# Start-up PE warm-up and first-tile ordering, paired gate-expansion batches in the mixed rounds, and a split final store

A Trainium2 kernel in raw Bass, reviewed for correctness before it was run.

## The reference

~~~python
import math, functools
import jax, jax.numpy as jnp
from jax import lax
import numpy as np
D_MODEL = 2048
BATCH = 1
SEQ = 256
DEPTH = 1
DEC_BATCH = 8
DEC_SEQ = 1
PAST_LEN = 2048
PAGE_SIZE = 128
CONV_WIDTH = D_MODEL // 2
RET_WIDTH = D_MODEL - CONV_WIDTH
RET_HEADS = 8
RET_HEAD_DIM = RET_WIDTH // RET_HEADS
CONV_K = 3
RET_CHUNK = 128
ROPE_BASE = 10000.0
IN_WIDTH = 3 * CONV_WIDTH + 4 * RET_WIDTH
PEER_HEADS = 8
PEER_NKEYS = 128
PEER_N = PEER_NKEYS * PEER_NKEYS
PEER_QDIM = 256
PEER_HALF = PEER_QDIM // 2
PEER_TOPK = 16
PEER_TOKEN_BLOCK = 128
EPS = 1e-6
GN_EPS = 1e-5
kernel_name = "hymba_conv_retention_peer_step"
def rmsnorm(x, g):
    xf = x.astype(jnp.float32)
    y = xf * lax.rsqrt(jnp.mean(xf * xf, axis=-1, keepdims=True) + EPS) * g.astype(jnp.float32)
    return y.astype(x.dtype)
def rotary(x, pos):
    half = x.shape[-1] // 2
    inv = ROPE_BASE ** (-jnp.arange(half, dtype=jnp.float32) / half)
    ang = pos.astype(jnp.float32)[:, None] * inv[None, :]
    cos = jnp.cos(ang)[None, :, None, :]
    sin = jnp.sin(ang)[None, :, None, :]
    x1, x2 = x[..., :half], x[..., half:]
    return jnp.concatenate([x1 * cos - x2 * sin, x1 * sin + x2 * cos], axis=-1)
def retention(q, k, v, s0):
    b, t, nh, d = q.shape
    c = math.gcd(t, RET_CHUNK)
    n = t // c
    log_g = jnp.log(1.0 - 2.0 ** (-5.0 - jnp.arange(nh, dtype=jnp.float32)))
    i = jnp.arange(c, dtype=jnp.float32)
    diff = i[:, None] - i[None, :]
    decay = jnp.where(diff[None] >= 0, jnp.exp(jnp.maximum(diff, 0.0)[None] * log_g[:, None, None]), 0.0)
    xi = jnp.exp((i[:, None] + 1.0) * log_g[None, :])
    zeta = jnp.exp((c - 1.0 - i[:, None]) * log_g[None, :])
    g_c = jnp.exp(c * log_g)
    def to_chunks(a):
        return a.reshape(b, n, c, nh, d).transpose(1, 0, 2, 3, 4)
    def step(s, blk):
        qc, kc, vc = blk
        sc = jnp.einsum('bnhd,bmhd->bhnm', qc, kc) * decay[None]
        o_in = jnp.einsum('bhnm,bmhe->bnhe', sc, vc)
        o_cross = jnp.einsum('bnhd,bhde->bnhe', qc, s) * xi[None, :, :, None]
        s_new = g_c[None, :, None, None] * s + jnp.einsum('bmhd,bmhe->bhde', kc * zeta[None, :, :, None], vc)
        return s_new, o_in + o_cross
    s_fin, out = lax.scan(step, s0, (to_chunks(q), to_chunks(k), to_chunks(v)))
    out = out.transpose(1, 0, 2, 3, 4).reshape(b, t, nh, d)
    return out, s_fin
def mixer(h, conv_buf, ret_state, pos, w_in, conv_w, ret_gn_g, ret_gn_b, w_out):
    b, t, _ = h.shape
    proj = jnp.einsum('btd,de->bte', h, w_in)
    cuts = [CONV_WIDTH, 2 * CONV_WIDTH, 3 * CONV_WIDTH,
            3 * CONV_WIDTH + RET_WIDTH, 3 * CONV_WIDTH + 2 * RET_WIDTH, 3 * CONV_WIDTH + 3 * RET_WIDTH]
    bg, cg, hc, q, k, v, g = jnp.split(proj, cuts, axis=-1)
    u = cg * hc
    full = jnp.concatenate([conv_buf.astype(u.dtype), u], axis=1)
    conv_out = sum([full[:, j:j + t] * conv_w[j] for j in range(CONV_K)])
    y_conv = bg * conv_out
    new_buf = full[:, t:]
    qh = rotary(q.reshape(b, t, RET_HEADS, RET_HEAD_DIM).astype(jnp.float32), pos)
    kh = rotary(k.reshape(b, t, RET_HEADS, RET_HEAD_DIM).astype(jnp.float32), pos) * (RET_HEAD_DIM ** -0.5)
    vh = v.reshape(b, t, RET_HEADS, RET_HEAD_DIM).astype(jnp.float32)
    o, s_new = retention(qh, kh, vh, ret_state.astype(jnp.float32))
    mu = jnp.mean(o, axis=-1, keepdims=True)
    var = jnp.mean(jnp.square(o - mu), axis=-1, keepdims=True)
    o = ((o - mu) * lax.rsqrt(var + GN_EPS)).reshape(b, t, RET_WIDTH)
    o = o * ret_gn_g.astype(jnp.float32) + ret_gn_b.astype(jnp.float32)
    y_ret = (jax.nn.silu(g.astype(jnp.float32)) * o).astype(h.dtype)
    y = jnp.concatenate([y_conv, y_ret], axis=-1)
    out = jnp.einsum('bte,ed->btd', y, w_out)
    return out, new_buf.astype(conv_buf.dtype), s_new.astype(ret_state.dtype)
def peer(h, w_q, sub_keys, u_tab, v_tab):
    b, t, d = h.shape
    nt = b * t
    blk = math.gcd(nt, PEER_TOKEN_BLOCK)
    xb_all = h.reshape(nt // blk, blk, d)
    def block(xb):
        q = jnp.einsum('td,de->te', xb, w_q).reshape(blk, PEER_HEADS, 2, PEER_HALF).astype(jnp.float32)
        sc = jnp.einsum('thcd,hckd->thck', q, sub_keys.astype(jnp.float32))
        v1, i1 = lax.top_k(sc[:, :, 0], PEER_TOPK)
        v2, i2 = lax.top_k(sc[:, :, 1], PEER_TOPK)
        cand = (v1[..., :, None] + v2[..., None, :]).reshape(blk, PEER_HEADS, PEER_TOPK * PEER_TOPK)
        cidx = (i1[..., :, None] * PEER_NKEYS + i2[..., None, :]).reshape(blk, PEER_HEADS, PEER_TOPK * PEER_TOPK)
        best, pos = lax.top_k(cand, PEER_TOPK)
        idx = jnp.take_along_axis(cidx, pos, axis=-1)
        gate = jax.nn.softmax(best, axis=-1)
        u = u_tab[idx]
        act = jax.nn.gelu(jnp.einsum('td,thkd->thk', xb, u).astype(jnp.float32), approximate=False)
        w = (gate * act).astype(xb.dtype)
        return jnp.einsum('thk,thkd->td', w, v_tab[idx])
    return lax.map(block, xb_all).reshape(b, t, d)
def trunk(x, conv_bufs, ret_states, pos, norm_mix_g, w_in, conv_w, ret_gn_g, ret_gn_b, w_out,
          norm_ffn_g, peer_w_q, peer_sub_keys, peer_u, peer_v, norm_final_g):
    new_conv, new_ret = [], []
    for l in range(DEPTH):
        mix, cb, rs = mixer(rmsnorm(x, norm_mix_g[l]), conv_bufs[l], ret_states[l], pos,
                            w_in[l], conv_w[l], ret_gn_g[l], ret_gn_b[l], w_out[l])
        x = x + mix
        x = x + peer(rmsnorm(x, norm_ffn_g[l]), peer_w_q[l], peer_sub_keys[l], peer_u[l], peer_v[l])
        new_conv.append(cb)
        new_ret.append(rs)
    return rmsnorm(x, norm_final_g), jnp.stack(new_conv), jnp.stack(new_ret)
def setup_inputs(seed: int = 0) -> dict:
    key = jax.random.key(seed)
    ks = jax.random.split(key, 16)
    f32 = jnp.float32
    nrm = lambda k, s, sc: jax.random.normal(k, s, f32) * sc
    return {
        'x_prompt': nrm(ks[0], (BATCH, SEQ, D_MODEL), 1.0),
        'x_sample': nrm(ks[1], (DEC_BATCH, DEC_SEQ, D_MODEL), 1.0),
        'state_conv': nrm(ks[2], (DEPTH, DEC_BATCH, CONV_K - 1, CONV_WIDTH), 1.0),
        'state_ret': nrm(ks[3], (DEPTH, DEC_BATCH, RET_HEADS, RET_HEAD_DIM, RET_HEAD_DIM), 1.0),
        'norm_mix_g': 1.0 + nrm(ks[4], (DEPTH, D_MODEL), 0.02),
        'w_in': nrm(ks[5], (DEPTH, D_MODEL, IN_WIDTH), D_MODEL ** -0.5),
        'conv_w': nrm(ks[6], (DEPTH, CONV_K, CONV_WIDTH), CONV_K ** -0.5),
        'ret_gn_g': 1.0 + nrm(ks[7], (DEPTH, RET_WIDTH), 0.02),
        'ret_gn_b': nrm(ks[8], (DEPTH, RET_WIDTH), 0.02),
        'w_out': nrm(ks[9], (DEPTH, D_MODEL, D_MODEL), D_MODEL ** -0.5),
        'norm_ffn_g': 1.0 + nrm(ks[10], (DEPTH, D_MODEL), 0.02),
        'peer_w_q': nrm(ks[11], (DEPTH, D_MODEL, PEER_HEADS * PEER_QDIM), D_MODEL ** -0.5),
        'peer_sub_keys': nrm(ks[12], (DEPTH, PEER_HEADS, 2, PEER_NKEYS, PEER_HALF), PEER_HALF ** -0.5),
        'peer_u': nrm(ks[13], (DEPTH, PEER_N, D_MODEL), D_MODEL ** -0.5),
        'peer_v': nrm(ks[14], (DEPTH, PEER_N, D_MODEL), PEER_HEADS ** -0.5),
        'norm_final_g': 1.0 + nrm(ks[15], (D_MODEL,), 0.02),
    }
def reference(x_prompt, x_sample, state_conv, state_ret, norm_mix_g, w_in, conv_w, ret_gn_g, ret_gn_b,
              w_out, norm_ffn_g, peer_w_q, peer_sub_keys, peer_u, peer_v, norm_final_g):
    weights = (norm_mix_g, w_in, conv_w, ret_gn_g, ret_gn_b, w_out, norm_ffn_g,
               peer_w_q, peer_sub_keys, peer_u, peer_v, norm_final_g)
    p_conv0 = jnp.zeros((DEPTH, BATCH, CONV_K - 1, CONV_WIDTH), state_conv.dtype)
    p_ret0 = jnp.zeros((DEPTH, BATCH, RET_HEADS, RET_HEAD_DIM, RET_HEAD_DIM), state_ret.dtype)
    pos_p = jnp.arange(SEQ, dtype=jnp.int32)
    y_prompt, prompt_state_conv, prompt_state_ret = trunk(x_prompt, p_conv0, p_ret0, pos_p, *weights)
    pos_s = PAST_LEN + jnp.arange(DEC_SEQ, dtype=jnp.int32)
    y_sample, sample_state_conv, sample_state_ret = trunk(x_sample, state_conv, state_ret, pos_s, *weights)
    return (y_prompt, y_sample, prompt_state_conv, prompt_state_ret, sample_state_conv, sample_state_ret)
_drawn_inputs = setup_inputs
def setup_inputs(seed=0):
    import zlib
    import numpy as np
    out = dict(_drawn_inputs(seed))
    spreads = {}
    factors = {'ret_gn_g': 11.877, 'ret_gn_b': 12.096, 'norm_final_g': 20.664, 'norm_ffn_g': 12.939}
    for name, (base, spread) in spreads.items():
        noise = np.random.default_rng([zlib.crc32(name.encode()), seed]).standard_normal(out[name].shape)
        drawn = base * np.exp(spread * noise) if base else spread * noise
        out[name] = __import__('jax').numpy.asarray(drawn.astype(out[name].dtype))
    for name, factor in factors.items():
        out[name] = (out[name] * factor).astype(out[name].dtype)
    return out
~~~

## The kernel before

This version passed the check below.

Parts that the change does not touch are left out, as marked.

~~~python
from contextlib import ExitStack, contextmanager
import numpy as np
import concourse.bass as bass
from concourse import mybir
F32 = mybir.dt.float32
F32R = mybir.dt.float32r
U32 = mybir.dt.uint32
BF16 = mybir.dt.bfloat16
ALU = mybir.AluOpType
ACT = mybir.ActivationFunctionType
AX = mybir.AxisListType
P = 128
D = 2048
NPROMPT, NSAMPLE = 256, 8
T = NPROMPT + NSAMPLE
CH = D // P
HEADS = 8
HD = 128
PAST = 2048
NK, TOPK = 128, 16
SETS = 2 * HEADS
PICKS = HEADS * TOPK
EPS, GN_EPS = 1e-6, 1e-5
HALF = 8
HCOLS = HALF * P
RING = 4
BANKS = 4
SQ_RING = 4
FINAL = ((0, 4), (4, 4), (8, 4), (12, 2), (14, 1), (15, 1))
GROUP = 8
GROUPS = NK // GROUP
SPAN = 64
GB = 8
BATCHES = T // GB
STAGED = 3
BLOCKS = BATCHES // STAGED
QUAD = 4
QUADS = SPAN // QUAD
PARTS = 3
LEAD = 7
MIXED = GROUPS - LEAD
assert GROUPS * GROUP == 2 * SPAN and BATCHES * GB == T and BLOCKS * STAGED == BATCHES and GROUP == 2 * QUAD
T_HEADS, T_CONV, T_OUT, T_Q = 4 * HEADS, 3 * HEADS, CH, SETS
W_CONV = T_HEADS
W_OUT = W_CONV + T_CONV
W_Q = W_OUT + T_OUT
W_U0 = W_Q + T_Q
W_MAIN = W_U0 + GROUP
TILES_ROUND = 2 * GROUP
TILES = W_MAIN + (GROUPS - 1) * TILES_ROUND + GROUP
OUTS_ROUND = GROUP + CH
C_LEAD = W_U0
C_MAIN = C_LEAD + LEAD * GROUP
C_TAIL = C_MAIN + MIXED * TILES_ROUND
assert C_TAIL + (GROUPS - MIXED) * GROUP == TILES
assert W_CONV == BANKS * HEADS and W_CONV % (2 * BANKS) == 0
FREED_U0 = (T_HEADS + T_CONV) // BANKS
FREED_MAIN = FREED_U0 + LEAD * GROUP // BANKS
FREED_TAIL = FREED_MAIN + MIXED * OUTS_ROUND // BANKS
CONST_LOADS = 7
LEAD_TILES = LEAD * GROUP
ROUTE_AT = 32
ROUTE = ((LEAD + 1) * GROUP - ROUTE_AT) * T
BATCH_AT = 31
LEAD_BATCHES, ROUND_BATCHES = {}, {}
def place_batches():
    n = 0
    for k in range(BATCH_AT, LEAD_TILES):
        many = min(1 + (k - BATCH_AT) % 2, BATCHES - n)
        LEAD_BATCHES[k] = tuple(range(n, n + many))
        n += many
    assert n == BATCHES
    for g in range(1, MIXED):
        for k in (1, 4, 6, 9, 12, 14):
            if n < 2 * BATCHES:
                ROUND_BATCHES[g, k] = (n,)
                n += 1
    assert n == 2 * BATCHES and max(ROUND_BATCHES)[0] < GROUPS // 2 - 1
place_batches()
EXP_AT = 15
TURN_AT = 27
RECTS = ((0, 1, 16), (1, 3, 8), (4, 4, 3), (8, 8, 1))
NCAND = sum(na * nb for _, na, nb in RECTS)
ROW_LENGTHS = [nb for _, na, nb in RECTS for _ in range(na)]
ROW_STARTS = [sum(ROW_LENGTHS[:a]) for a in range(TOPK)]
TOK = ((0, 128), (128, 128), (256, 8))
ROWS = ((P, slice(0, 2)), (NSAMPLE, slice(2, 3)))
CHUNK_ORDER = [HEADS * part + h for h in range(HEADS) for part in (5, 4, 3, 6)] + \
              [HEADS * part + j for j in range(HEADS) for part in (2, 1, 0)]
CONSTS = {}
def layout_consts():
# ... lines 92 to 98 left out
NCONST = layout_consts()
KEEP = CONSTS["cosq"][0]
# ... lines 101 to 146 left out
def build(nc, halves, xT, conv_state, ret_state, norm_mix, conv_w, gn_g, gn_b, norm_ffn, keysT, norm_fin,
          consts, out_yT, out_conv, out_pret, out_sret):
    with ExitStack() as ctx:
        def sb(name, shape, dt=F32, scope=ctx):
            return scope.enter_context(nc.sbuf_tensor(name, shape, dt))
        def sem(name):
            return ctx.enter_context(nc.semaphore(name))
# ... lines 154 to 225 left out
        values = nc.dram_tensor("values", (P, NSAMPLE), F32).ap()
        gates = nc.dram_tensor("gates", (2 * QUADS, P, BLOCKS, QUAD, STAGED * GB), F32).ap()
# ... lines 228 to 281 left out
        gate_rest = carve(1, T)
        bank = [ctx.enter_context(nc.psum_tensor(f"bank{b}", [P, 512], F32)) for b in range(8)]
        ones, ident, iota = (keep[:, CONSTS[n][0]:sum(CONSTS[n])] for n in ("ones", "ident", "iota"))
        def table(name):
            a, n = CONSTS[name]
            return tables[:, a - KEEP:a - KEEP + n]
        raw_full = [sem(f"raw_full{s}") for s in range(RING)]
        hi_done = sem("hi_done")
        lo_done = sem("lo_done")
        half_used = sem("half_used")
        bank_free = [sem(f"bank_free{b}") for b in range(BANKS)]
        keep_in = sem("keep_in")
        consts_in = sem("consts_in")
        gain_in = sem("gain_in")
        warm_set = sem("warm_set")
        xh_ready = sem("xh_ready")
        x2_ready = sem("x2_ready")
        x2h_ready = sem("x2h_ready")
        r_turned = sem("r_turned")
        r_tok_ready = sem("r_tok_ready")
        silu_done = sem("silu_done")
        x_in = [sem(f"x_in{c}") for c in range(4)]
        keys_in = sem("keys_in")
        sq_ready = sem("sq_ready")
        sq_used = sem("sq_used")
        sq_summed = sem("sq_summed")
        sum_done = sem("sum_done")
        ms_ready = sem("ms_ready")
        root_ready = sem("root_ready")
        norm_ready = sem("norm_ready")
        swap_ready = sem("swap_ready")
# ... lines 313 to 346 left out
        gate_exp = sem("gate_exp")
        picks_ready = sem("picks_ready")
        picks_turned = sem("picks_turned")
        gb_ready = sem("gb_ready")
        gb_used = sem("gb_used")
        gb_out = sem("gb_out")
        gates_stored = [sem(f"gates_stored{i}") for i in range(2)]
        first_gates = [sem(f"first_gates{i}") for i in range(2)]
        gates_in = [sem(f"gates_in{i}") for i in range(2)]
        gt_ready = sem("gt_ready")
        wh_ready = sem("wh_ready")
        w_ready = sem("w_ready")
        y_scaled = sem("y_scaled")
        y_out = sem("y_out")
        stored = sem("stored")
        conv_stored = sem("conv_stored")
        dve_step = sem("dve_step")
        block = ctx.enter_context(nc.Block())
        def steps_of(h):
            if not isinstance(h, int):
                return True, True, True
            return h < HEADS, 1 <= h <= HEADS, h >= 2
        def y_turn(c):
            return {HEADS - 1: HEADS, HEADS: HEADS - 1}.get(c, c)
        def loads_tiles(h):
            return not isinstance(h, int) or h <= HEADS
        def tokens_of(b):
            return bass.ds(b * GB, GB)
        def slot_of(g, k):
            return bass.ds((g % LEAD) * GROUP + k, 1)
        def stage_of(b):
            return b % 2 if b < BLOCKS else 0
        def stored_of(b, i):
            return sum(stage_of(n) == i for n in range(b))
        def wait_gates(eng, half):
            for i in range(2):
                eng.wait_ge(gates_stored[i], 16 * stored_of((half + 1) * BLOCKS, i))
        def expanded(buf):
            if buf is None:
                return wexp_hi, wexp_lo
            return xhi[:, buf * GROUP:(buf + 1) * GROUP], xlo[:, buf * GROUP:(buf + 1) * GROUP]
        def u_tile(g):
            return W_U0 if isinstance(g, int) and g == 0 else W_MAIN + (g - 1) * TILES_ROUND
        def v_tile(g):
            last = isinstance(g, int) and g == GROUPS - 1
            return W_MAIN + g * TILES_ROUND + (0 if last else GROUP)
        @block.sync
        def _(sp):
            def x_block(c):
                sp.dma_start(acc[:, 4 * c:4 * c + 4, :], xT[:, 4 * c:4 * c + 4, :]).then_inc(x_in[c], 16)
            def first_half(s):
                sp.dma_start(raw[:, s], halves[s]).then_inc(raw_full[s], 16)
            sp.dma_start(gains[:, 0, :], norm_mix).then_inc(gain_in, 16)
            x_block(0)
            first_half(0)
# ... lines 402 to 405 left out
            first_half(2)
            sp.dma_start(keep[:], consts[:, 0:KEEP]).then_inc(keep_in, 16)
            first_half(3)
            def fetch(n, at):
                for s in range(RING):
                    sp.wait_ge(lo_done, n + s - (RING - 1))
                    sp.dma_start(raw[:, s], halves[at + s]).then_inc(raw_full[s], 16)
            turns = 2 * GROUP // RING
            with sp.Fori(1, 2 * (C_LEAD + GROUP) // RING) as r:
                fetch(r * RING, r * RING)
            with sp.Fori(1, LEAD) as g:
                for i in range(turns):
                    fetch(2 * (C_LEAD + g * GROUP) + i * RING, 2 * u_tile(g) + i * RING)
            with sp.Fori(0, MIXED) as g:
                n = 2 * (C_MAIN + g * TILES_ROUND)
                for i in range(turns):
                    fetch(n + i * RING, 2 * u_tile(g + LEAD) + i * RING)
                for i in range(turns):
                    fetch(n + 2 * GROUP + i * RING, 2 * v_tile(g) + i * RING)
            with sp.Fori(MIXED, GROUPS - 1) as g:
                for i in range(turns):
                    fetch(2 * (C_TAIL + (g - MIXED) * GROUP) + i * RING, 2 * v_tile(g) + i * RING)
            g = GROUPS - 1
            for i in range(turns):
                fetch(2 * (C_TAIL + (g - MIXED) * GROUP) + i * RING, 2 * v_tile(g) + i * RING)
            for b, (c, n) in enumerate(FINAL):
                sp.wait_ge(y_out, b + 1)
                sp.dma_start(out_yT[:, c:c + n, :], acc[:, c:c + n, :]).then_inc(stored, 16)
            sp.wait_ge(stored, len(FINAL) * 16)
            sp.wait_ge(conv_stored, 16)
            sp.wait_ge(st_stored, 32 * HEADS)
        @block.gpsimd
        def _(pool):
            pool.wait_ge(x_in[3], 16)
            pool.dma_start(tables[:], consts[:, KEEP:NCONST]).then_inc(consts_in, 16)
            for i, g in ((1, norm_ffn), (2, norm_fin)):
                pool.dma_start(gains[:, i, :], g).then_inc(consts_in, 16)
            pool.dma_start(gn[:, 0, :], gn_g).then_inc(consts_in, 16)
            pool.dma_start(gn[:, 1, :], gn_b).then_inc(consts_in, 16)
            pool.dma_start(cw[:], conv_w).then_inc(consts_in, 16)
            pool.dma_start(sconv[:], conv_state).then_inc(consts_in, 16)
            sret = ret_state.rearrange("b h d e -> h d b e")
            sret_out = out_sret.rearrange("b h d e -> h d b e")
            pool.dma_start(s_old[:], sret[0]).then_inc(s_in, 16)
# ... lines 450 to 493 left out
        def _(act):
            def hi_half(r, off):
                s = off % RING
                act.wait_ge(raw_full[s], 16 * (r + off // RING + 1))
                if not (isinstance(r, int) and RING * r + off < RING):
                    act.wait_ge(half_used, RING * r + off - (RING - 1))
                nc.scalar.copy(whi[:, s], raw[:, s]).then_inc(hi_done, 1)
            def ahead(r, k):
                hi_half(r, 2 * k + 2)
                hi_half(r, 2 * k + 3)
            def tile_done(r, k):
                act.wait_ge(half_used, RING * r + 2 * k + 2)
            def squares_of(c, n, src):
                if not (isinstance(n, int) and n < CH + 2):
                    act.wait_ge(sq_used, n - 1)
                nc.scalar.activation(pair[:, c % 2], src, ACT.Square).then_inc(sq_ready, 1)
            def root(n):
                act.wait_ge(ms_ready, n - 1)
# ... lines 512 to 518 left out
            def state_parts(p):
                for sem_, of, need, done in ((snew_ready, s_new, 0, s_part1), (s_rest1, s_rest, 1, s_part2)):
                    for t in range(2):
                        act.wait_ge(sem_, 2 * p + t + 1)
                        some = slice(4 * t, 4 * t + 4)
                        nc.scalar.copy(s_parts[:, need, some], of[:, some]).then_inc(done, 1)
            def swap(k):
                nc.scalar.copy(swapped[0:64, k - 1], bank[k][64:128, 0:T])
# ... lines 527 to 541 left out
            def first_squares():
                hi_half(0, 2)
                hi_half(0, 3)
                for c in range(CH):
                    if c >= SQ_RING + 2:
                        act.wait_ge(sq_used, c - SQ_RING + 1)
                    place = squares[:, c % SQ_RING] if c > 1 else pair[:, c]
                    nc.scalar.activation(place, acc[:, c, :], ACT.Square).then_inc(sq_ready, 1)
                    if c == HALF - 1:
                        hi_half(0, 4)
# ... lines 552 to 629 left out
            def query_tiles(i):
                for k in range(4):
# ... lines 632 to 641 left out
                    act.wait_ge(x2_ready, i * 4 + k + 1)
                    nc.scalar.copy(xhi[:, bass.ds(i * 4 + k, 1), :], pair[:, k % 2].unsqueeze(1)).then_inc(x2h_ready, 1)
            query_tiles(0)
            with act.Fori(1, SETS // 4) as i:
# ... lines 646 to 677 left out
            def weigh_hi(g, j, freed, buf):
                for k in (2 * j, 2 * j + 1):
                    if k == 0:
                        act.wait_ge(half_used, freed)
                    act.wait_ge(gt_ready, g * GROUP + k + 1)
                    nc.scalar.copy(expanded(buf)[0][:, k:k + 1], hid[:, slot_of(g, k)]).then_inc(wh_ready, 1)
                if j % 2 and g + 1 < GROUPS:
                    fetch_gates(g + 1, j // 2)
            def rounds(g):
                r = C_MAIN // 2 + g * (TILES_ROUND // 2)
                for k in range(TILES_ROUND):
                    ahead(r, k)
                    for m in ROUND_BATCHES.get((g, k - 1), ()):
                        stage_out(m)
                    if k < QUAD:
                        weigh_hi(g, k, RING * r, None)
                    elif g == MIXED - 1 and GROUP <= k < GROUP + QUAD:
                        weigh_hi(g + 1, k - GROUP, RING * r + 2 * GROUP, 0)
                    if 0 < k <= GROUP:
# ... lines 697 to 704 left out
            for g in range(MIXED):
                rounds(g)
            for g in range(MIXED, GROUPS - 1):
                v_round(g, (g - MIXED) % 2)
            load_root(2)
            r = C_TAIL // 2 + (GROUPS - 1 - MIXED) * (GROUP // 2)
            for c in range(CH):
                if c % 2 == 0 and c // 2 < GROUP - 1:
                    ahead(r, c // 2)
                act.wait_ge(bank_free[c % BANKS],
                            FREED_TAIL + (GROUPS - 1 - MIXED) * (CH // BANKS) + c // BANKS + 1)
                squares_of(c, 2 * CH + c, acc[:, c, :])
                nc.scalar.activation(acc[:, c, :], acc[:, c, :], ACT.Identity, scale=gains[:, 2, c:c + 1])\
                    .then_inc(y_scaled, 1)
            root_of_sum(3)
        @block.tensor
        def _(pe):
            def half(r, off, out, mh, ml, start, stop, waits=()):
                s = off % RING
                pe.wait_ge(lo_done, RING * r + off + 1)
                for c in range(HALF):
                    for sem_, need in (waits[c] if c in waits else ()):
                        pe.wait_ge(sem_, need)
                    nc.tensor.matmul(out, whi[:, s, c], mh[c], start=start and c == 0, stop=False)
                    nc.tensor.matmul(out, whi[:, s, c], ml[c], start=False, stop=False)
                    mm = nc.tensor.matmul(out, wlo[:, s, c], mh[c], start=False, stop=stop and c == HALF - 1)
                mm.then_inc(half_used, 1)
            def out_free(o4, off):
                if o4 is None or isinstance(o4, int) and BANKS * o4 + off < BANKS:
                    return
                pe.wait_ge(bank_free[off % BANKS], o4 + off // BANKS)
            def tile(r, k, o4, off, hi_, lo_, waits=({}, {}), between=None):
                out_free(o4, off)
                b = bank[off % BANKS][:, 0:T]
                half(r, 2 * k, b, [hi_[:, c, :] for c in range(HALF)], [lo_[:, c, :] for c in range(HALF)],
                     True, False, waits[0])
                if between:
                    between()
                half(r, 2 * k + 1, b, [hi_[:, HALF + c, :] for c in range(HALF)],
                     [lo_[:, HALF + c, :] for c in range(HALF)], False, True, waits[1])
            def sum_over_partitions(n):
                if n == 1:
                    pe.wait_ge(keep_in, 16)
                pe.wait_ge(sq_used, n * CH - (n == 3))
                parts = {1: (pair[:, 0], pair[:, 1]), 2: (total,), 3: (total, pair[:, 1])}[n]
                for i, part in enumerate(parts):
                    if n == 3 and i:
                        pe.wait_ge(sq_ready, 3 * CH)
                    mm = nc.tensor.matmul(bank[7][:, 0:T], ones, part, start=i == 0, stop=i == len(parts) - 1)
                mm.then_inc(sum_done, 1)
            def norm_waits(base):
                return tuple({c: [(norm_ready, base + (s * HALF + c) // 2 + 1)] for c in range(0, HALF, 2)}
                             for s in range(2))
            def turn(p):
                pe.wait_ge(bank_free[0], p + 1)
                pe.wait_ge(rot_ready, 2 * p + 2)
                for t in range(2):
                    nc.tensor.transpose(bank[4][:, t * P:(t + 1) * P], vT[:, t * P:(t + 1) * P], ident)
                for t in range(2):
                    nc.tensor.transpose(bank[5][:, t * P:(t + 1) * P], kT[:, t * P:(t + 1) * P], ident)
                for t in range(2):
                    mm = nc.tensor.matmul(bank[6][:, t * P:(t + 1) * P], kT[:, t * P:(t + 1) * P],
                                          qT[:, t * P:(t + 1) * P], start=True, stop=True)
                mm.then_inc(turned, 1)
            def states(p):
                if not (isinstance(p, int) and p == 0):
# ... lines 771 to 773 left out
                for t in range(2):
                    mm = nc.tensor.matmul(bank[7][:, t * P:(t + 1) * P], k_tok[:, t], v_tok[:, t],
                                          start=True, stop=True)
                mm.then_inc(st_done, 1)
            def outputs(p):
                pe.wait_ge(s1_ready, p + 1)
                nc.tensor.matmul(bank[6][:, 0:P], v_tok[:, 0], scored[:, 0], start=True, stop=True)
                nc.tensor.matmul(bank[6][:, P:2 * P], v_tok[:, 1], scored[:, 1], start=True, stop=False)
                nc.tensor.matmul(bank[6][:, P:2 * P], state1[:], qx[:], start=False, stop=True)
                pe.wait_ge(q_parts_ready, p + 1)
                pe.wait_ge(s_parts_ready, 2 * p + 2)
                for b in range(NSAMPLE):
                    at = NPROMPT + PARTS * b
                    for n in range(PARTS):
                        mm = nc.tensor.matmul(bank[6][:, at:at + PARTS], s_parts[:, n, b], q_parts[:, b],
                                              start=n == 0, stop=n == PARTS - 1)
                mm.then_inc(o_done, 1)
            def mean(p):
                pe.wait_ge(o_ready, p + 1)
                pe.wait_ge(os_ready, p + 1)
                nc.tensor.matmul(bank[7][:, 0:T], ones, oT[:], start=True, stop=True).then_inc(mean_done, 1)
            def variance(p):
                pe.wait_ge(dsq_ready, p + 1)
                nc.tensor.matmul(bank[7][:, 0:T], ones, gnorm[:], start=True, stop=True).then_inc(var_done, 1)
            def head(h):
                r, first = h * 2, isinstance(h, int) and h == 0
                tiles, att, _ = steps_of(h)
                for k, part in enumerate((turn, states, outputs, mean)):
                    if att:
                        part(h - 1)
                    if tiles:
                        tile(r, k, h, k, xghi, xglo, norm_waits(0) if first and k == 0 else ({}, {}),
                             (lambda: sum_over_partitions(1)) if first and k == 2 else None)
                    elif loads_tiles(h):
                        tile(W_CONV // 2, k, W_CONV // BANKS, k, xghi, xglo)
                if att:
                    variance(h - 1)
            for h in range(2):
                head(h)
            with pe.Fori(2, HEADS) as h:
                head(h)
            head(HEADS)
            for k in range(BANKS, T_CONV):
                tile(W_CONV // 2, k, W_CONV // BANKS, k, xghi, xglo)
            def out_tiles(i):
                first = isinstance(i, int) and i == 0
                for k in range(4):
                    w = ({}, {})
                    if first and k == 0:
                        w = tuple({c: [(y_ready, y_turn(s * HALF + c) + 1)] for c in range(HALF)} for s in range(2))
                    if not first:
                        pe.wait_ge(x1_ready, i * 4 + k - 3)
                    tile(W_OUT // 2 + i * 2, k, FREED_U0 if first else None, k, xhi, xlo, w)
            out_tiles(0)
            with pe.Fori(1, CH // 4) as i:
                out_tiles(i)
            def score(j, b):
                pe.wait_ge(q_ready, j + 1)
                if not isinstance(j, int) or j >= 2:
                    pe.wait_ge(sc_ready, j - 1)
                for t, (t0, n) in enumerate(TOK):
                    mm = nc.tensor.matmul(bank[4 + b][0:n, t * NK:(t + 1) * NK], qs[:, b, t0:t0 + n],
                                          keys_sb[:, j, :], start=True, stop=True)
                mm.then_inc(sc_done, 1)
            def query_tiles(i):
                first = isinstance(i, int) and i == 0
                for k in range(4):
                    w = norm_waits(CH // 2) if first and k == 0 else ({}, {})
                    if first:
                        pe.wait_ge(x1_ready, CH - BANKS + k + 1)
                    else:
                        pe.wait_ge(q_ready, i * 4 + k - 3)
                    b = bank[k][:, 0:T]
# ... lines 847 to 851 left out
                    else:
                        if first and k == 1:
                            pe.wait_ge(x2_ready, 1)
                            for t, (t0, n) in enumerate(TOK):
                                mm = nc.tensor.matmul(bank[7][0:n, t:t + 1], rstd[:, t0:t0 + n], ident[:, 0:1],
                                                      start=True, stop=True)
                            mm.then_inc(r_turned, 1)
                            pe.wait_ge(keys_in, 32)
                        score(i * 4 + k - 1, (k - 1) % 2)
# ... lines 861 to 866 left out
            def batch(n, e):
# ... lines 868 to 870 left out
                for t in range(GB):
                    o = bank[4 + e][:, t * SPAN:(t + 1) * SPAN]
                    for part in range(PARTS):
                        mm = nc.tensor.matmul(o, onehot2[:, e, t], gated1[:, e, part, t],
                                              start=part == 0, stop=part == PARTS - 1)
                mm.then_inc(gb_used, 1)
            for k in range(GROUP):
                if k < BANKS:
# ... lines 879 to 894 left out
            for b, src in ((4, pick1), (5, pick2), (6, pgate)):
                for t, (t0, n) in enumerate(TOK):
                    flat = src[:, t].rearrange("p h k -> p (h k)")
                    mm = nc.tensor.transpose(bank[b][:, t0:t0 + n], flat[0:n], ident[0:n, 0:n])
            mm.then_inc(picks_turned, 1)
            for n in range(TURN_AT, LEAD_TILES):
                lead_tile(n // GROUP, n % GROUP)
                for m in LEAD_BATCHES.get(n, ()):
                    batch(m, m % 2)
            def v_tiles(r, k0, o4, off0, g, buf, hook):
                w_hi, w_lo = expanded(buf)
                for k in range(GROUP):
                    for s in range(2):
                        off = off0 + 2 * k + s
                        out_free(o4, off)
                        w = {0: [(w_ready, (g + 1) * GROUP)]} if k == 0 and s == 0 else {}
                        half(r, 2 * (k0 + k) + s, bank[off % BANKS][:, 0:T], [w_hi[:, c] for c in range(GROUP)],
                             [w_lo[:, c] for c in range(GROUP)], True, True, w)
                    hook(k0 + k)
            def rounds(g):
                r = C_MAIN // 2 + g * (TILES_ROUND // 2)
                o4 = FREED_MAIN + g * (OUTS_ROUND // BANKS)
                def hook(k):
                    for m in ROUND_BATCHES.get((g, k), ()):
                        batch(m, m % 2)
                for k in range(GROUP):
                    tile(r, k, o4, k, xhi, xlo)
                    hook(k)
                v_tiles(r, GROUP, o4, GROUP, g, None, hook)
            def v_round(g, buf):
                v_tiles(C_TAIL // 2 + (g - MIXED) * (GROUP // 2), 0, FREED_TAIL + (g - MIXED) * (CH // BANKS), 0, g, buf,
                        lambda k: None)
            for g in range(MIXED):
                rounds(g)
            for g in range(MIXED, GROUPS):
                v_round(g, (g - MIXED) % 2)
            sum_over_partitions(3)
        @block.vector
        def _(dve):
            v = nc.vector
            ch = Chain(dve, dve_step)
            v.memset(warm[:, 0:1], 1.0).then_inc(warm_set, 1)
            def lo_half(r, off):
                s = off % RING
                dve.wait_ge(hi_done, RING * r + off + 1)
                v.tensor_tensor(wlo[:, s], raw[:, s], whi[:, s].bitcast(F32), ALU.subtract).then_inc(lo_done, 1)
            def ahead(r, k):
                lo_half(r, 2 * k + 2)
                lo_half(r, 2 * k + 3)
            def tile_done(r, k):
                dve.wait_ge(half_used, RING * r + 2 * k + 2)
            def mean_square(scale, eps, src, need):
                for s_, n_ in need:
                    dve.wait_ge(s_, n_)
                v.tensor_scalar(meansq, src, scale, eps, ALU.mult, ALU.add).then_inc(ms_ready, 1)
            def reciprocal_root(n, out=rstd, mean=meansq, scale=1.0):
                dve.wait_ge(root_ready, n)
                ch.did(v.scalar_tensor_tensor(out=newton, in0=rstd, scalar=-0.5 * scale, in1=mean, op0=ALU.mult, op1=ALU.mult))
# ... lines 953 to 957 left out
            def times_gains_low(i, c):
                dve.wait_ge(xh_ready, i * CH + c + 1)
                ins = v.scalar_tensor_tensor(out=xglo[:, c, :], in0=acc[:, c, :], scalar=gains[:, i, c:c + 1],
                                             in1=xghi[:, c, :].bitcast(F32), op0=ALU.mult, op1=ALU.subtract)
                if c % 2:
                    ins.then_inc(norm_ready, 1)
            for c in range(CH):
# ... lines 965 to 967 left out
                if c == 11:
                    lo_half(0, 1)
            def add_square(c, n, of):
                dve.wait_ge(sq_ready, n + 1)
                if c == 0:
                    v.tensor_scalar(total, of, EPS * D / P, None, ALU.add).then_inc(sq_used, 1)
                else:
                    dve.wait_ge(sq_used, n)
                    v.tensor_tensor(total, total, of, ALU.add).then_inc(sq_used, 1)
            def first_norm():
                for c in range(2, CH, 2):
# ... lines 979 to 985 left out
                    else:
                        v.tensor_tensor(pair[:], pair[:], two, ALU.add).then_inc(sq_used, 2)
                    if c == HALF - 2:
                        lo_half(0, 4)
# ... lines 990 to 1062 left out
            def normed(p):
                reciprocal_root(p + 2)
                if not (isinstance(p, int) and p == 0):
                    dve.wait_ge(y_ready, y_turn(p) if isinstance(p, int) else p)
                ch.did(v.tensor_tensor(yv[:], dev[:], rstd, ALU.mult))
                ch.wait()
# ... lines 1069 to 1079 left out
            def gates_out(p):
                dve.wait_ge(half_used, RING * (p * 2) + 2 * BANKS)
                v.tensor_tensor(gate_raw[:], bank[3][:, 0:T], rx[:], ALU.mult).then_inc(bank_free[3], 1)
            def head(h):
# ... lines 1084 to 1122 left out
            def split_y(c):
# ... lines 1124 to 1126 left out
                v.tensor_tensor(xlo[:, bass.ds(c, 1), :], yv[:].unsqueeze(1),
                                xhi[:, bass.ds(c, 1), :].bitcast(F32), ALU.subtract).then_inc(y_ready, 1)
            for h in range(2):
                head(h)
# ... lines 1131 to 1184 left out
            for c in range(CH):
                ahead(W_OUT // 2, c)
                tile_done(W_OUT // 2, c)
                v.tensor_tensor(acc[:, c, :], bank[c % BANKS][:, 0:T], acc[:, c, :], ALU.add).then_inc(x1_ready, 1)
                if c:
                    add_square(c - 1, CH + c - 1, pair[:, (c - 1) % 2])
# ... lines 1191 to 1442 left out
            def weigh(g, j, buf):
                if j < QUAD:
                    for k in (2 * j, 2 * j + 1):
                        if k % QUAD == 0:
                            if g:
                                dve.wait_ge(gates_in[k // QUAD], 16 * g)
                            else:
                                dve.wait_ge(first_gates[k // QUAD], 16)
                        one = hid[:, slot_of(g, k)].rearrange("p a t -> p (a t)").rearrange("p (b t) -> p b t", b=BLOCKS)
                        v.tensor_tensor(one, one, here[:, k // QUAD, :, k % QUAD], ALU.mult).then_inc(gt_ready, 1)
                if 0 < j <= QUAD:
                    hi, lo = expanded(buf)
                    for k in (2 * j - 2, 2 * j - 1):
                        dve.wait_ge(wh_ready, g * GROUP + k + 1)
                        v.tensor_tensor(lo[:, k:k + 1], hid[:, slot_of(g, k)], hi[:, k:k + 1].bitcast(F32),
                                        ALU.subtract).then_inc(w_ready, 1)
            def add_out(r, k, off, j):
                dve.wait_ge(half_used, RING * r + 2 * k + j % 2 + 1)
                v.tensor_tensor(acc[:, j, :], bank[off % BANKS][:, 0:T], acc[:, j, :], ALU.add)\
                    .then_inc(bank_free[off % BANKS], 1)
            def add_tile(r, k):
                for j in (2 * (k - GROUP), 2 * (k - GROUP) + 1):
                    add_out(r, k, GROUP + j, j)
            def add_pair(r, k):
                for j in (2 * k, 2 * k + 1):
                    add_out(r, k, j, j)
            def rounds(g):
                r = C_MAIN // 2 + g * (TILES_ROUND // 2)
                if g == 0 or g >= LEAD:
                    hidden(FREED_MAIN + g * (OUTS_ROUND // BANKS))
                for k in range(TILES_ROUND):
                    ahead(r, k)
                    if k < GROUP:
                        weigh(g, k, None)
                    else:
                        if g == MIXED - 1:
                            weigh(g + 1, k - GROUP, 0)
                        if k > GROUP:
                            add_tile(r, k - 1)
                    for m in ROUND_BATCHES.get((g, k + 1), ()):
                        batch_in(m)
                add_tile(r, TILES_ROUND - 1)
            def v_round(g, buf):
                r = C_TAIL // 2 + (g - MIXED) * (GROUP // 2)
                if g == MIXED:
                    hidden(FREED_TAIL)
                for k in range(GROUP):
                    ahead(r, k)
                    weigh(g + 1, k, 1 - buf)
                    if k:
                        add_pair(r, k - 1)
                add_pair(r, GROUP - 1)
            for g in range(MIXED):
                rounds(g)
            for g in range(MIXED, GROUPS - 1):
                v_round(g, (g - MIXED) % 2)
            r = C_TAIL // 2 + (GROUPS - 1 - MIXED) * (GROUP // 2)
            for k in range(GROUP):
                if k < GROUP - 1:
                    ahead(r, k)
                for j in (2 * k, 2 * k + 1):
                    add_out(r, k, j, j)
                    if j:
                        add_square(j - 1, 2 * CH + j - 1, pair[:, (j - 1) % 2])
            reciprocal_root(HEADS + 3, rstd, bank[7][:, 0:T], 1.0 / D)
            dve.wait_ge(y_scaled, CH)
            for c, n in FINAL:
                part = acc[:, c:c + n, :]
                v.tensor_tensor(part, part, rstd.unsqueeze(1).to_broadcast([P, n, T]), ALU.mult).then_inc(y_out, 1)
def kernel(x_prompt, x_sample, state_conv, state_ret, norm_mix_g, w_in, conv_w, ret_gn_g, ret_gn_b, w_out,
           norm_ffn_g, peer_w_q, peer_sub_keys, peer_u, peer_v, norm_final_g):
    import concourse.bacc as bacc
    from concourse.bass_utils import run_bass_kernel_spmd
    a = np.asarray
    f = np.float32
    def tiles_of(w, order):
        n_in, n_out = w.shape
        return w.reshape(n_in // P, P, n_out // P, P)[order].transpose(2, 1, 0, 3)
# ... lines 1521 to 1524 left out
    vv = a(peer_v)[0].reshape(GROUPS, GROUP, P, GROUP, 2, P).transpose(0, 3, 2, 4, 1, 5)
    halves = np.empty((2 * TILES, P, HALF, P), f)
    def put(tile, block):
        n = block.shape[0]
        halves[2 * tile:2 * (tile + n)].reshape(n, 2, P, HALF, P)[:] = \
            block.reshape(n, P, 2, HALF, P).transpose(0, 2, 1, 3, 4)
    put(0, win[CHUNK_ORDER])
    put(W_OUT, wout)
# ... lines 1533 to 1558 left out
    args = [nc.dram_tensor(n, x.shape, F32, kind="ExternalInput").ap() for n, x in arrays.items()]
    outs = (("yT", (P, CH, T)), ("conv_new", (P, HEADS, 2 + 2 * NSAMPLE)), ("ret_prompt", (HEADS, HD, HD)),
            ("ret_sample", (NSAMPLE, HEADS, HD, HD)))
    args += [nc.dram_tensor(n, s, F32, kind="ExternalOutput").ap() for n, s in outs]
# ... lines 1563 to 1571 left out
~~~

## The change

The change trims idle time at both ends of the kernel and in the mixed rounds. At the start, PE runs matmuls on a zeroed tile until data arrives, and the first two weight tiles use the high parts before the low parts are ready. In the mixed rounds, gate-expansion batches are still prepared singly on DVE, but PE and ACT take them in pairs. At the end, the last square sum moves ahead of the last output add, and the output is stored in growing pieces from two DMA queues.

~~~diff
--- before.py
+++ after.py
@@ -25,9 +25,10 @@
 HCOLS = HALF * P
 RING = 4
 BANKS = 4
 SQ_RING = 4
-FINAL = ((0, 4), (4, 4), (8, 4), (12, 2), (14, 1), (15, 1))
+FINAL = ((0, 1), (1, 1), (2, 2), (4, 4), (8, 4), (12, 4))
+IDLE_MATMULS = 46
 GROUP = 8
 GROUPS = NK // GROUP
 SPAN = 64
 GB = 8
@@ -62,8 +63,9 @@
 ROUTE_AT = 32
 ROUTE = ((LEAD + 1) * GROUP - ROUTE_AT) * T
 BATCH_AT = 31
 LEAD_BATCHES, ROUND_BATCHES = {}, {}
+ROUND_PREPARED = {}
 def place_batches():
     n = 0
     for k in range(BATCH_AT, LEAD_TILES):
         many = min(1 + (k - BATCH_AT) % 2, BATCHES - n)
@@ -72,9 +74,13 @@
     assert n == BATCHES
     for g in range(1, MIXED):
         for k in (1, 4, 6, 9, 12, 14):
             if n < 2 * BATCHES:
-                ROUND_BATCHES[g, k] = (n,)
+                ROUND_PREPARED[g, k] = (n,)
+                if n % 2 == BATCHES % 2 and n + 1 < 2 * BATCHES:
+                    first = n
+                else:
+                    ROUND_BATCHES[g, k] = tuple(range(first, n + 1))
                 n += 1
     assert n == 2 * BATCHES and max(ROUND_BATCHES)[0] < GROUPS // 2 - 1
 place_batches()
 EXP_AT = 15
@@ -293,8 +299,9 @@
         keep_in = sem("keep_in")
         consts_in = sem("consts_in")
         gain_in = sem("gain_in")
         warm_set = sem("warm_set")
+        zeros_set = sem("zeros_set")
         xh_ready = sem("xh_ready")
         x2_ready = sem("x2_ready")
         x2h_ready = sem("x2h_ready")
         r_turned = sem("r_turned")
@@ -358,8 +365,9 @@
         w_ready = sem("w_ready")
         y_scaled = sem("y_scaled")
         y_out = sem("y_out")
         stored = sem("stored")
+        stored2 = sem("stored2")
         conv_stored = sem("conv_stored")
         dve_step = sem("dve_step")
         block = ctx.enter_context(nc.Block())
         def steps_of(h):
@@ -427,12 +435,14 @@
                     fetch(2 * (C_TAIL + (g - MIXED) * GROUP) + i * RING, 2 * v_tile(g) + i * RING)
             g = GROUPS - 1
             for i in range(turns):
                 fetch(2 * (C_TAIL + (g - MIXED) * GROUP) + i * RING, 2 * v_tile(g) + i * RING)
-            for b, (c, n) in enumerate(FINAL):
+            for b in range(0, len(FINAL), 2):
+                c, n = FINAL[b]
                 sp.wait_ge(y_out, b + 1)
                 sp.dma_start(out_yT[:, c:c + n, :], acc[:, c:c + n, :]).then_inc(stored, 16)
-            sp.wait_ge(stored, len(FINAL) * 16)
+            sp.wait_ge(stored, 16 * len(range(0, len(FINAL), 2)))
+            sp.wait_ge(stored2, 16 * len(range(1, len(FINAL), 2)))
             sp.wait_ge(conv_stored, 16)
             sp.wait_ge(st_stored, 32 * HEADS)
         @block.gpsimd
         def _(pool):
@@ -716,8 +726,12 @@
                 squares_of(c, 2 * CH + c, acc[:, c, :])
                 nc.scalar.activation(acc[:, c, :], acc[:, c, :], ACT.Identity, scale=gains[:, 2, c:c + 1])\
                     .then_inc(y_scaled, 1)
             root_of_sum(3)
+            for b in range(1, len(FINAL), 2):
+                c, n = FINAL[b]
+                act.wait_ge(y_out, b + 1)
+                act.dma_start(out_yT[:, c:c + n, :], acc[:, c:c + n, :]).then_inc(stored2, 16)
         @block.tensor
         def _(pe):
             def half(r, off, out, mh, ml, start, stop, waits=()):
                 s = off % RING
@@ -728,8 +742,31 @@
                     nc.tensor.matmul(out, whi[:, s, c], mh[c], start=start and c == 0, stop=False)
                     nc.tensor.matmul(out, whi[:, s, c], ml[c], start=False, stop=False)
                     mm = nc.tensor.matmul(out, wlo[:, s, c], mh[c], start=False, stop=stop and c == HALF - 1)
                 mm.then_inc(half_used, 1)
+            def half_low_last(r, off, out, mh, ml, start, stop, waits):
+                s = off % RING
+                pe.wait_ge(hi_done, RING * r + off + 1)
+                for c in range(HALF):
+                    for sem_, need in (waits[c] if c in waits else ()):
+                        pe.wait_ge(sem_, need)
+                    nc.tensor.matmul(out, whi[:, s, c], mh[c], start=start and c == 0, stop=False)
+                    nc.tensor.matmul(out, whi[:, s, c], ml[c], start=False, stop=False)
+                pe.wait_ge(lo_done, RING * r + off + 1)
+                for c in range(HALF):
+                    mm = nc.tensor.matmul(out, wlo[:, s, c], mh[c], start=False, stop=stop and c == HALF - 1)
+                mm.then_inc(half_used, 1)
+            def first_tile():
+                hs = [[x[:, n * HALF + c, :] for c in range(HALF)] for n in range(2) for x in (xghi, xglo)]
+                waits = norm_waits(0)
+                b = bank[0][:, 0:T]
+                half(0, 0, b, hs[0], hs[1], True, False, waits[0])
+                half_low_last(0, 1, b, hs[2], hs[3], False, True, waits[1])
+            def second_tile():
+                hs = [[x[:, n * HALF + c, :] for c in range(HALF)] for n in range(2) for x in (xghi, xglo)]
+                b = bank[1][:, 0:T]
+                half_low_last(0, 2, b, hs[0], hs[1], True, False, {})
+                half(0, 3, b, hs[2], hs[3], False, True)
             def out_free(o4, off):
                 if o4 is None or isinstance(o4, int) and BANKS * o4 + off < BANKS:
                     return
                 pe.wait_ge(bank_free[off % BANKS], o4 + off // BANKS)
@@ -800,15 +837,21 @@
                 tiles, att, _ = steps_of(h)
                 for k, part in enumerate((turn, states, outputs, mean)):
                     if att:
                         part(h - 1)
-                    if tiles:
-                        tile(r, k, h, k, xghi, xglo, norm_waits(0) if first and k == 0 else ({}, {}),
-                             (lambda: sum_over_partitions(1)) if first and k == 2 else None)
+                    if first and k == 0:
+                        first_tile()
+                    elif first and k == 1:
+                        second_tile()
+                    elif tiles:
+                        tile(r, k, h, k, xghi, xglo, between=(lambda: sum_over_partitions(1)) if first and k == 2 else None)
                     elif loads_tiles(h):
                         tile(W_CONV // 2, k, W_CONV // BANKS, k, xghi, xglo)
                 if att:
                     variance(h - 1)
+            pe.wait_ge(zeros_set, 1)
+            for _ in range(IDLE_MATMULS):
+                nc.tensor.matmul(bank[7][:, 0:T], xhi[:, 0, 0:P], xhi[:, 0], start=True, stop=True)
             for h in range(2):
                 head(h)
             with pe.Fori(2, HEADS) as h:
                 head(h)
@@ -933,8 +976,9 @@
         def _(dve):
             v = nc.vector
             ch = Chain(dve, dve_step)
             v.memset(warm[:, 0:1], 1.0).then_inc(warm_set, 1)
+            v.memset(xhi[:, 0].bitcast(F32), 0.0).then_inc(zeros_set, 1)
             def lo_half(r, off):
                 s = off % RING
                 dve.wait_ge(hi_done, RING * r + off + 1)
                 v.tensor_tensor(wlo[:, s], raw[:, s], whi[:, s].bitcast(F32), ALU.subtract).then_inc(lo_done, 1)
@@ -1478,9 +1522,9 @@
                         if g == MIXED - 1:
                             weigh(g + 1, k - GROUP, 0)
                         if k > GROUP:
                             add_tile(r, k - 1)
-                    for m in ROUND_BATCHES.get((g, k + 1), ()):
+                    for m in ROUND_PREPARED.get((g, k + 1), ()):
                         batch_in(m)
                 add_tile(r, TILES_ROUND - 1)
             def v_round(g, buf):
                 r = C_TAIL // 2 + (g - MIXED) * (GROUP // 2)
@@ -1500,10 +1544,12 @@
             for k in range(GROUP):
                 if k < GROUP - 1:
                     ahead(r, k)
                 for j in (2 * k, 2 * k + 1):
+                    if j == CH - 1:
+                        add_square(j - 1, 2 * CH + j - 1, pair[:, (j - 1) % 2])
                     add_out(r, k, j, j)
-                    if j:
+                    if 0 < j < CH - 1:
                         add_square(j - 1, 2 * CH + j - 1, pair[:, (j - 1) % 2])
             reciprocal_root(HEADS + 3, rstd, bank[7][:, 0:T], 1.0 / D)
             dve.wait_ge(y_scaled, CH)
             for c, n in FINAL:
~~~

## The check

The check is the build for the chip, then a run in the instruction-level simulator with its race detector on. The run must end, and the outputs must be finite and agree with the reference within bounds. The ways it can end:

A. it passes
B. a data race: two accesses to the same memory (SBUF, PSUM or DRAM) that nothing orders, a PSUM bank conflict among them
C. a semaphore race: a wait that different increments can meet, or an increment or clear that is not ordered with a wait and can change what the wait sees
D. deadlock or hang: instructions wait on each other for ever, whether the build finds the cycle, the simulator stops, or the run times out
E. NaN or inf turns up in an output or on the way
F. wrong values: finite, but they differ from the reference by more than the check allows
G. a read of memory that was never written or still holds another tile's data, or an access out of bounds
H. the build refuses the kernel: no space, an operand or instruction that the hardware rules do not allow, or a check of the builder such as low-precision accumulation
I. the chip stops the program with an error

## The review, before the run

**Batch schedule (least trusted).** `T = 264` and `GB = 8` give `BATCHES = 33`, so the second half covers n = 33..65, an odd count.

An odd n sets `first = n` only if `n + 1 < 2 * BATCHES`. Every other n stores `tuple(range(first, n + 1))`. Six batches per round place 63, 64 and 65 in g = 6 at k = 1, 4 and 6:
- n = 63: `first = 63`.
- n = 64: `ROUND_BATCHES[6, 4] = (63, 64)`.
- n = 65: 66 < 66 is false, so the else branch runs with `first` still 63. `ROUND_BATCHES[6, 6] = (63, 64, 65)`.

PE therefore runs `batch(63)` and `batch(64)` twice, and ACT runs `stage_out(63)` and `stage_out(64)` twice. DVE follows `ROUND_PREPARED` and prepares each once. The assertions check only n and the largest round, so the build accepts this.

**What orders the repeated batch 63.** It uses e = 1: `onehot2[:, 1]`, `gated1[:, 1]` and bank 5. DVE's `batch_in(65)` writes the same operand slot in trip 5, after `ahead(r, 5)`. The hidden wait for the slot is presumably on `gb_used` and is met by the first run of 63.

PE reaches the repeat in `hook(6)`, after tile 6. Tile 6 needs `lo_done` for offsets 12 and 13, which come from `ahead(r, 5)`, before `batch_in(65)`. A `gb_ready` wait for index 63 was met long before. So DVE's write and PE's second read of slot 1 are unordered.

**Bank 5.** ACT first reads batch 63's result in trip 5. PE's repeated write needs only the older `gb_out` count, if the hidden wait goes by n. Tile 6 depends on ACT's `ahead(r, 5)`, which precedes that `stage_out`, so nothing makes the read finish first.

In trip 7, `ahead(r, 7)` needs at most `half_used >= RING*r + 14`, which is the end of tile 6 and precedes the repeats. The second `stage_out(63)` then finds its count met and may read bank 5 while PE writes it. The Trainium skill, "PSUM — Partial Sum Buffer", says the hardware does not arbitrate such accesses.

If DVE wins, batch 63's staging slot also receives batch 65's gates. The missing order is the earlier complaint. Extra increments on `>=` waits cause no hang.

**Other pairs.** Rounds 1 to 5 start on odd n, so pairs land at k = 4, 9 and 14. Their operands are prepared at DVE trips 0/3, 5/8 and 11/13. Each pair uses both slots and both banks once. Safe.

**Start-up matmuls.** `zeros_set` orders the memset before 46 reads of `xhi[:, 0]`. Later `xhi` writers should follow `half_used` from later PE work. Bank 7 is next written by PE itself in `sum_over_partitions(1)`. Remaining doubts are an alias of `xhi` in the hidden allocation and acceptance of an F32 memset feeding an F32R matmul.

**First two tiles.** `half_low_last` waits `hi_done` before `whi` and `lo_done` before `wlo`. `hs[0..3]` are high/low of half 0, then high/low of half 1. Offsets 0–3 match the old `tile` calls. The second tile needs no norm waits because the first took them all. The `start` and `stop` flags span one group per bank, and each half increments `half_used` once.

**Tail.** `add_square(14)` now precedes `add_out(15)`. Its square needs output 14, already released, and the `sq_used` count of `add_square(12)`, earlier on DVE, but not output 15, so there is no cycle. `sq_used` still reaches 3·CH − 1 for `sum_over_partitions(3)`.

**Final stores.** `FINAL` covers 1+1+2+4+4+4 = 16 chunks without overlap. SP stores pieces 0, 2 and 4 and ACT stores 1, 3 and 5. Each waits `y_out >= b + 1`. SP waits for 48 on both `stored` and `stored2`. Safe.

**Numerics.** The first two tiles only reorder additions. The stale range alone threatens values.

Chances: A 5%, B 82%, C 3%, D 2%, E 1%, F 3%, G 1%, H 3%, I 0%.

Forecast: B.

## The result

The version failed with a data race.

~~~text
RaceCondition: Single-core race (core 0)
READ(gated1) without proper synchronization with prior op WRITE(gated1) which is DVE instruction #2040, but this READ is only synchronized with DVE instructions through #2037.
Prior Instruction I-25251 : DVE TensorTensor wait:S[dve_step]>=404 out=[dt.bfloat16@gated1_set+1536:[[3072, 128], [1, 512]]] in=[dt.bfloat16@onehot1_set:[[512, 128], [1, 512]], dt.bfloat16@stats_set+512:[[1584, 128], [2, 8], [0, 32], [1, 2]]] op=AluOpType.mult 
Current Instruction I-16837 :  PE Matmult wait:S[gb_out]>=62 out=[dt.float32@bank5_set:[[512, 128], [1, 64]]] in=[dt.bfloat16@gated1_set+1536:[[3072, 128], [1, 64]], dt.bfloat16@onehot2_set+1024:[[2048, 128], [1, 128]]] start_tensor_calc=True stop_tensor_calc=False tile_size=(128, 128) tile_position=(0, 0) 
~~~

## The repair

A later version passed the same check. Against the failing version:

~~~diff
--- before.py
+++ after.py
@@ -70,22 +70,21 @@
     for k in range(BATCH_AT, LEAD_TILES):
         many = min(1 + (k - BATCH_AT) % 2, BATCHES - n)
         LEAD_BATCHES[k] = tuple(range(n, n + many))
         n += many
     assert n == BATCHES
     for g in range(1, MIXED):
         for k in (1, 4, 6, 9, 12, 14):
             if n < 2 * BATCHES:
                 ROUND_PREPARED[g, k] = (n,)
-                if n % 2 == BATCHES % 2 and n + 1 < 2 * BATCHES:
-                    first = n
-                else:
-                    ROUND_BATCHES[g, k] = tuple(range(first, n + 1))
+                odd = (n - BATCHES) % 2
+                if odd or n + 1 == 2 * BATCHES:
+                    ROUND_BATCHES[g, k] = tuple(range(n - odd, n + 1))
                 n += 1
     assert n == 2 * BATCHES and max(ROUND_BATCHES)[0] < GROUPS // 2 - 1
 place_batches()
 EXP_AT = 15
 TURN_AT = 27
 RECTS = ((0, 1, 16), (1, 3, 8), (4, 4, 3), (8, 8, 1))
 NCAND = sum(na * nb for _, na, nb in RECTS)
 ROW_LENGTHS = [nb for _, na, nb in RECTS for _ in range(na)]
 ROW_STARTS = [sum(ROW_LENGTHS[:a]) for a in range(TOPK)]
~~~

## Why

The fault is in `place_batches()`. The old test lets a batch open a pair only `if n % 2 == BATCHES % 2 and n + 1 < 2 * BATCHES:`. Every other batch closes one with `ROUND_BATCHES[g, k] = tuple(range(first, n + 1))`.

With `BATCHES` = 33, this loop places n = 33 to 65, an odd number of batches. Six fit in each round, so g = 6 receives the last three:
- n = 63 at k = 1 sets `first = 63`.
- n = 64 at k = 4 stores (63, 64).
- n = 65 at k = 6 has the parity of an opener, but 66 < 66 is false. It falls into the else branch with `first` still 63 and stores (63, 64, 65).

PE and ACT both follow `ROUND_BATCHES`, so each is told to handle 63 and 64 twice. DVE follows `ROUND_PREPARED` and prepares each batch once.

Batches 63 and 65 share slot 1, because `batch(m, m % 2)` picks the slot. DVE reaches `batch_in(65)` in trip k = 5 of round 6, after `ahead(r, 5)`. PE reaches the repeated `batch(63, 1)` in `hook(6)`. The first run of 63 had already raised `gb_used`, which presumably frees the slot. Tile 6 needs `lo_done` only for offsets 12 and 13, which `ahead(r, 5)` supplies before `batch_in(65)` begins. Nothing in the printed code therefore places the repeated reads before or after DVE's new writes.

The message fits this by its offsets:
- One slot of `gated1` is PARTS × GB × SPAN = 3 × 8 × 64 = 1536 elements, so `gated1_set+1536` is slot 1, part 0.
- The DVE write `[1, 512]` there is all eight tokens of that part.
- The read has `onehot2_set+1024` and `bank5_set`, with `start_tensor_calc=True stop_tensor_calc=False`. That is e = 1, t = 0, part 0.
- `gb_out` >= 62 equals n − 1 for n = 63, if the hidden wait follows that form.

The write is called the prior one, so in the simulator DVE's write to part 0 of the slot came before the repeat's read of it.

The repair replaces the carried variable with `odd = (n - BATCHES) % 2`. It closes a group with `if odd or n + 1 == 2 * BATCHES:` and stores `tuple(range(n - odd, n + 1))`. For n = 65, `odd` is 0 and the group is (65,). Every earlier pair comes out as before, (63, 64) included, so the only effect is that 63 and 64 leave the last group. This is a cure: each batch is consumed once, and no wait is added or widened. All the altered lines belong to it.

The warm-up matmuls, the reordered first tiles, the tail and the split stores are the same in the repaired version, which passed. They had no part in the failure.

The bodies of `batch_in` and `stage_out` and the waits of `batch` are left out above. The evidence therefore does not settle what DVE #2037 is, or whether a bank 5 conflict or wrong gates would have followed.

## On a chip

It would probably do harm. The Trainium skill, "Trainium Architecture — The Big Picture", says the engines run in parallel and that unsynced access to the same memory is a real hazard, so the repeated matmuls could take batch 65's operands or a mixture of both. By the code, wrong gates would follow if ACT's second `stage_out(63)` stored that result, but its body is left out and no run on a chip is shown.

## The review in hindsight

The review was right in letter and cause. The deciding step was running the placement to its end with real numbers: "66 < 66 is false, so the else branch runs with `first` still 63." It then set `ROUND_PREPARED` against `ROUND_BATCHES` and named DVE's write for batch 65 and PE's second read of slot 1 as unordered. That is the pair in the tool text.

One consequence was passed over. The review says "Extra increments on `>=` waits cause no hang" and stops there. Each PE `batch` ends with `mm.then_inc(gb_used, 1)`. After 0 to 64 have run once the count is 65, and the repeat of 63 brings it to 66. If ACT waits for n + 1 before staging batch n, `stage_out(65)` could start before batch 65 has run. That wait is left out above, and no run shows this effect.

## What to carry to other kernels

When work is grouped into pairs, count the items and trace the last, incomplete group by hand. A variable carried over from the previous group can make that group repeat old members.

When one schedule is split into a producer's table and a consumer's table, check that both name every item exactly once; assertions on the counter alone do not show it. A repeated consumer finds its old `>=` waits already met, so those waits do not protect a slot that the producer has since been allowed to reuse.
